# A change to a kernel

A Trainium2 kernel in Tile for eight cores. Each change is traced through the code before it is run; then its result is given, and at the end why.

## The inputs

From the reference program:

~~~python
D_MODEL = 1024
BATCH = 1
SEQ = 512
DEPTH = 2
N_MIXERS = 2
HEAD_DIM = 64
N_MIX_HEADS = 12
N_MEM_HEADS = 4
MEM_LEN = 256
D_MIX = N_MIX_HEADS * HEAD_DIM
D_MEM = N_MEM_HEADS * HEAD_DIM
D_CAT = D_MIX + D_MEM
D_FF = -(-8 * D_MODEL // (3 * 256)) * 256
N_REL_BUCKETS = 32
REL_MAX_EXACT = 16
REL_MAX_DIST = 2048
Q_BLOCK = 128
NSA_KV_HEADS = 2
NSA_GROUP = N_MIX_HEADS // NSA_KV_HEADS
CMP_LEN = 32
CMP_STRIDE = 16
CMP_HIDDEN = 256
SEL_BLOCK = 64
N_SEL = 16
WINDOW = 512
N_BRANCH = 3
FORCE_BONUS = 1e4
NSA_IN = D_MIX + 6 * NSA_KV_HEADS * HEAD_DIM + N_MIX_HEADS * N_BRANCH + D_MEM
Q_LORA = 256
KV_LORA = 128
IDX_HEADS = 8
IDX_DIM = 64
DSA_TOPK = 256
DSA_IN = Q_LORA + KV_LORA + IDX_DIM + IDX_HEADS + D_MEM
N_NSA_LAYERS = (DEPTH + 1) // 2
N_DSA_LAYERS = DEPTH // 2
NEG = -1e30
EPS = 1e-6
kernel_name = 'hybrid_nsa_dsa_memory_trunk'
~~~

The reference program's inputs, by name, type and shape, before any split over the cores:

~~~text
x: bfloat16 [1, 512, 1024]
mem: bfloat16 [1, 256, 1024]
rel_bias: bfloat16 [32, 12]
norm_mix: bfloat16 [2, 1024]
norm_ffn: bfloat16 [2, 1024]
norm_mem: bfloat16 [2, 1024]
w_mem_kv: bfloat16 [2, 1024, 512]
w_out: bfloat16 [2, 1024, 1024]
ffn_gate: bfloat16 [2, 1024, 2816]
ffn_up: bfloat16 [2, 1024, 2816]
ffn_down: bfloat16 [2, 2816, 1024]
nsa_w_in: bfloat16 [1, 1024, 1828]
nsa_gate_b: bfloat16 [1, 36]
nsa_cmp_pos_k: bfloat16 [1, 32, 64]
nsa_cmp_pos_v: bfloat16 [1, 32, 64]
nsa_cmp_k_w1: bfloat16 [1, 2048, 256]
nsa_cmp_k_b1: bfloat16 [1, 256]
nsa_cmp_k_w2: bfloat16 [1, 256, 64]
nsa_cmp_k_b2: bfloat16 [1, 64]
nsa_cmp_v_w1: bfloat16 [1, 2048, 256]
nsa_cmp_v_b1: bfloat16 [1, 256]
nsa_cmp_v_w2: bfloat16 [1, 256, 64]
nsa_cmp_v_b2: bfloat16 [1, 64]
dsa_w_in: bfloat16 [1, 1024, 712]
dsa_q_norm: bfloat16 [1, 256]
dsa_kv_norm: bfloat16 [1, 128]
dsa_w_q_up: bfloat16 [1, 256, 768]
dsa_w_uk: bfloat16 [1, 128, 12, 64]
dsa_w_uv: bfloat16 [1, 128, 12, 64]
dsa_w_q_idx: bfloat16 [1, 256, 512]
dsa_kidx_norm: bfloat16 [1, 64]
norm_final: bfloat16 [1024]
~~~

## The kernel

This version passes the check below. Parts that the changes do not touch are left out, as marked.

~~~python
import math
import ml_dtypes
import numpy as np
import concourse.bass as bass
from concourse import mybir
F32 = mybir.dt.float32
I32 = mybir.dt.int32
F32R = mybir.dt.float32r
BF = mybir.dt.bfloat16
H16 = mybir.dt.float16
AF = mybir.ActivationFunctionType
ALU = mybir.AluOpType
# ... lines 13 to 18 left out
def input_shard_spec():
    return {
        "w_mem_kv": (None, None, ALL),
# ... lines 22 to 49 left out
def kernel(tc, ins, outs):
# ... lines 51 to 56 left out
    scr = nc.dram_tensor("bias_scratch", [13, PITCH], BF, kind="Internal")
    import contextlib
    es = contextlib.ExitStack()
    with es:
        sb = es.enter_context(tc.sbuf_pool(name="sb", bufs=1))
        wk = es.enter_context(tc.sbuf_pool(name="wk", bufs=2))
        ps = es.enter_context(tc.psum_pool(name="ps", bufs=1))
        def S(name, shape, dt=H16, tag=None):
            return sb.tile(shape, dt, name=name, tag=tag or name)
        def W(tag, shape, dt=H16, bufs=2):
            return wk.tile(shape, dt, name=tag, tag=tag, bufs=bufs)
        def WA(nm, shape, dt=H16):
            return wk.tile(shape, dt, name=nm, tag="WA", bufs=3)
        def WB(nm, shape, dt=H16):
            return wk.tile(shape, dt, name=nm, tag="WB", bufs=3)
        def P(tag, bufs):
            return ps.tile([128, 512], F32, name="ps" + tag, tag=tag, bufs=bufs)
        def PS_():
            return P("S", 3)
        def PF():
            return P("F", 2)
        def PT():
            return P("T", 2)
        def PM():
            return P("M", 1)
        es.enter_context(tc.manual_schedule())
        pid = nc.sync.partition_id()
        def after(load, ins):
            tc.add_manual_dep(load.ins, ins.ins.name, mybir.DependencyInfo(mybir.DependencyClass.Sync, mybir.DependencyReason.DATA), reason="pace loads")
        rows = S("rows", [96, 128], BF)
        dve.memset(rows[:], 0.0)
        relb = S("relb", [32, 13], BF)
        dve.memset(relb[:], 0.0)
        rows2 = S("rows2", [48, 128], BF)
        dve.memset(rows2[:], 0.0)
        w2 = S("w2", [64, 128], BF)
        dve.memset(w2[:], 0.0)
        gtab = WA("gtab", [13, 1024], BF)
        pool.memset(gtab[:, 512:1024], NEG)
        nidx = {}
        for n, nm in enumerate(("norm_mix", "norm_mem", "norm_ffn", "norm_final")):
# ... lines 98 to 101 left out
        def load_norm(eng, n, nm):
            src = ins[nm].rearrange("l (k p) -> (l k) p", p=128) if n < 3 else ins[nm].rearrange("(k p) -> k p", p=128)
            eng.dma_start(out=rows[16 * n:16 * n + src.shape[0], :], in_=src)
        cst = S("cst", [128, 1056], BF)
        xo = S("xo", [64, 1024], BF)
        win = sb.tile([128, 8, 1828], BF, name="win", tag="win")
        wsrc = ins["nsa_w_in"][0].rearrange("(k p) n -> p k n", p=128)
        early = sb.tile([128, 8192], BF, name="early", tag="yrecv")
        memx = early[:, 0:2048].rearrange("p (b d) -> p b d", b=2)
        wmem = early[:, 2048:3072].rearrange("p (l k n) -> p l k n", l=2, k=8)
        memT = early[:, 3072:5120].rearrange("p (k m) -> p k m", k=8)
        w1 = S("w1", [128, 2, 16, 32], BF)
        gb = S("gb", [64, 36], BF)
        tie = S("tie", [64, 512], F32)
        B = S("B", [128, 2, 3, 512], BF)
        cm = S("cm", [64, 256], BF)
        pool.memset(B[:, 0, :, 256:512], NEG)
        nc.scalar.dma_start(out=cst[:], in_=cdram[:, :])
        load_norm(nc.scalar, 0, "norm_mix")
        load_norm(nc.scalar, 1, "norm_mem")
        nc.scalar.dma_start(out=relb[:, 0:12], in_=ins["rel_bias"][:, :])
# ... lines 123 to 130 stand in the diff
        q.dma_start(out=w2[0:32, 0:64], in_=ins["nsa_cmp_k_w2"][0])
        q.dma_start(out=w2[32:64, 64:128], in_=ins["nsa_cmp_v_w2"][0])
        q.dma_start(out=rows2[36:37, 0:64], in_=ins["nsa_cmp_k_b2"][0:1, :])
        q.dma_start(out=rows2[36:37, 64:128], in_=ins["nsa_cmp_v_b2"][0:1, :])
        q.dma_start(out=rows2[37:38, 0:32], in_=ins["nsa_cmp_k_b1"][0:1, :])
        q.dma_start(out=rows2[37:38, 32:64], in_=ins["nsa_cmp_v_b1"][0:1, :])
        q.dma_start(out=rows2[32:34, :], in_=ins["dsa_q_norm"][0].rearrange("(k p) -> k p", p=128))
        q.dma_start(out=rows2[34:35, :], in_=ins["dsa_kv_norm"][0:1, :])
        q.dma_start(out=rows2[35:36, :].rearrange("p (a d) -> p a d", a=2), in_=ins["dsa_kidx_norm"][0:1, :].unsqueeze(1).to_broadcast([1, 2, 64]))
        def loads_b():
            nc.sync.dma_start(out=scr[:, bass.ds(pid * 32, 1024)], in_=gtab[:])
            nc.sync.dma_start(out=win[:, :, 0:384], in_=wsrc[:, :, 0:384])
        def loads_c(gate):
            t = nc.sync.dma_start(out=win[:, :, 384:768], in_=wsrc[:, :, 384:768])
            after(t, gate)
            for h in range(2):
                for T in range(3):
                    nk = 256 * (h + 1)
                    src = bass.AP(scr, 4 * T * PITCH + 511 - 256 * h, [[PITCH, 4], [-1, 32], [1, nk]])
                    nc.sync.dma_start(out=B[:, h, T, 0:nk], in_=src)
                if h == 0:
                    nc.sync.dma_start(out=win[:, :, 1536:1828], in_=wsrc[:, :, 1536:1828])
# ... lines 153 to 158 stand in the diff
            nc.sync.dma_start(out=cm[:], in_=bass.AP(scr, 12 * PITCH + 255, [[256, 2], [-1, 32], [1, 256]]))
        def load_wout(l):
            t = sb.tile([128, 8, 1024], BF, name="wout%d" % l, tag="wout")
            src = ins["w_out"][l].rearrange("(k p) n -> p k n", p=128)
            def piece(a):
                return lambda: nc.sync.dma_start(out=t[:, 2 * a:2 * a + 2, :], in_=src[:, 2 * a:2 * a + 2, :])
            return t, [piece(a) for a in range(4)]
        def load_ffn(l):
            g = sb.tile([128, 8, 352], BF, name="wg%d" % l, tag="wg")
            u = sb.tile([128, 8, 352], BF, name="wu%d" % l, tag="wu")
            d = sb.tile([128, 3, 1024], BF, name="wd%d" % l, tag="wd")
            return (g, u, d), [
                lambda: nc.sync.dma_start(out=g[:], in_=ins["ffn_gate"][l].rearrange("(k p) n -> p k n", p=128)),
                lambda: nc.sync.dma_start(out=u[:], in_=ins["ffn_up"][l].rearrange("(k p) n -> p k n", p=128)),
                lambda: nc.sync.dma_start(out=d[:, 0:2, :], in_=ins["ffn_down"][l, 0:256, :].rearrange("(k p) n -> p k n", p=128)),
                lambda: nc.sync.dma_start(out=d[0:96, 2, :], in_=ins["ffn_down"][l, 256:352, :]),
# ... lines 175 to 181 left out
        id16 = S("id16", [128, 128])
        dve.tensor_copy(id16[:], ident)
# ... lines 184 to 190 left out
        posT = S("posT", [128, 32], BF)
        scmask = S("scmask", [32, 3, 256], F32)
        def load_vecs2():
            p = PM()
            pe.matmul(p[:, 0:24], lhsT=rows[32:56, :], rhs=ident[32:56, 32:56], start=True, stop=True)
            dve.tensor_copy(vecs[:, 32:56], p[:, 0:24])
# ... lines 197 to 202 stand in the diff
                cc.wait_inc(cc.sems[0], inc, acquire=[dst])
        def bc(ap2, n):
            return ap2.unsqueeze(2).to_broadcast([ap2.shape[0], ap2.shape[1], n])
        def newton_steps(y, v):
            n = y.shape[-1]
            parts = y.shape[0]
# ... lines 209 to 223 left out
        def rsqrt_newton(y, v):
            for _ in newton_steps(y, v):
                pass
        def run(tasks, fillers=()):
            tasks = [(a, g) for a, g in tasks]
            fillers = [(a, g) for a, g in fillers]
# ... lines 230 to 236 stand in the diff
                        if next(f[1], fillers) is fillers:
                            fillers.remove(f)
                rnd += 1
        def rstd_of(ss_ap, n, dim, parts=128):
            t = W("rs_t", [128, 64], F32)
            dve.tensor_scalar(t[0:parts, 0:n], ss_ap, 1.0 / dim, EPS, op0=ALU.mult, op1=ALU.add)
# ... lines 243 to 245 left out
        def norm_feat(h_sb, gkey, out16, lo16=None):
# ... lines 247 to 251 left out
            p = PM()
# ... lines 253 to 273 left out
        rk = rmem[:, :, 0:256].bitcast(H16)
        rv0 = rmem[:, :, 256:384]
        rv1 = rmem[:, :, 384:448].bitcast(H16)
        def mem_stats():
            ss = W0["ss"] = W("mss", [128, 2], F32)
            junk = early[:, 7168:8192]
            for b in range(2):
                act.activation(junk, memx[:, b, :], AF.Square, accum_out=ss[:, b:b + 1])
        def g_mem_scale():
            ss = W0["ss"]
            t = W("mrs_t", [128, 2], F32)
            dve.tensor_scalar(t[:], ss[:], 1.0 / 1024, EPS, op0=ALU.mult, op1=ALU.add)
            yield
            r = W("mrs_r", [128, 2], F32)
            yield from newton_steps(r[:], t[:])
            yield
            rb = W("mrb", [128, 2, 128], F32, bufs=1)
# ... lines 291 to 297 stand in the diff
            rT = W("mrT", [64, 256], F32, bufs=1)
            act.copy(rT[:], pr[0:64, 0:256])
            W0["r"], W0["rT"] = r, rT
        def g_mem_T():
            wg32 = early[:, 5120:7168].bitcast(F32).rearrange("p (l k n) -> p l k n", l=2, k=8)
            wgh = W0["wgh"] = W("wgh", [128, 2, 8, 64], H16, bufs=1)
            wgl = W0["wgl"] = W("wgl", [128, 8, 64], H16, bufs=1)
            for b in range(2):
                for k4 in range(2):
                    p = PF()
                    for k in range(4):
                        kk = 4 * k4 + k
                        pe.matmul(p[:, 128 * k:128 * k + 128], lhsT=memx[:, b, 128 * kk:128 * kk + 128], rhs=ident, start=True, stop=True)
                    yield
                    (act.copy if k4 else dve.tensor_copy)(memT[:, 4 * k4:4 * k4 + 4, 128 * b:128 * b + 128], p[:].rearrange("p (k m) -> p k m", k=4))
                    yield
                l = b
                o = nidx[("norm_mem", l)]
                dve.tensor_tensor(wg32[:, l], wmem[:, l], bc(vecs[:, o:o + 8], 64), op=ALU.mult)
                yield
                act.copy(wgh[:, l], wg32[:, l])
                if l == 0:
                    dve.tensor_tensor(wgl[:], wg32[:, 0], wgh[:, 0], op=ALU.subtract)
                yield
        def g_memory():
            snd = W("msnd", [128, 448], F32, bufs=1)
            sk = snd[:, 0:256].bitcast(H16).rearrange("p (l m) -> p l m", l=2)
            sv0 = snd[:, 256:384].rearrange("p (b d) -> p b d", b=2)
            sv1 = snd[:, 384:448].bitcast(H16).rearrange("p (b d) -> p b d", b=2)
            pool.memset(sk[64:128, 1, :], 0.0)
            wgh, wgl, r, rT = W0["wgh"], W0["wgl"], W0["r"], W0["rT"]
            for l in range(2):
                ws = [wgh[:, l], wgl[:]][0:2 - l]
                n = 8 * len(ws)
                p = PF()
                i = 0
                for w in ws:
                    for k in range(8):
                        pe.matmul(p[0:64, 0:256], lhsT=w[:, k, :], rhs=memT[:, k, :], start=(i == 0), stop=(i == n - 1))
                        i += 1
                    yield
                if l == 0:
                    k32 = W("k32", [64, 256], F32, bufs=1)
                    dve.tensor_tensor(k32[:], p[0:64, 0:256], rT[0:64, :], op=ALU.mult)
                    yield
                    act.copy(sk[0:64, 0, :], k32[:])
                    yield
                    dve.tensor_tensor(sk[64:128, 0, :], k32[:], sk[0:64, 0, :], op=ALU.subtract)
                else:
                    dve.tensor_tensor(sk[0:64, 1, :], p[0:64, 0:256], rT[0:64, :], op=ALU.mult)
                p = PF()
                for b in range(2):
                    i = 0
                    for w in ws:
                        for k in range(8):
                            pe.matmul(p[:, 64 * b:64 * b + 64], lhsT=memT[:, k, 128 * b:128 * b + 128], rhs=w[:, k, :], start=(i == 0), stop=(i == n - 1))
                            i += 1
                    yield
                sv = sv0 if l == 0 else sv1
                dve.tensor_tensor(sv, p[:, 0:128].rearrange("p (b d) -> p b d", b=2), bc(r[:, 0:2], 64), op=ALU.mult)
                yield
            exchange(rmem[:], snd[:], repeat="R p f -> S p R f")
            W0["mem"] = True
        def transpose32(Psb, n, tag="PT32"):
            pt = PT()
            for kb in range(n):
                pe.transpose(pt[:, 128 * kb:128 * kb + 128], Psb[:, 128 * kb:128 * kb + 128], idf[:])
            t = WB(tag, [128, 4, 128], F32)
# ... lines 366 to 372 stand in the diff
                pe.matmul(p[st:st + 64, 256 * t:256 * t + 256], lhsT=qm[:, hm, :], rhs=rk[0:64, hm, 256:512], start=True, stop=True)
            nm = W("mnm", [128, 2], F32)
            dve.tensor_reduce(nm[:], p[:].rearrange("p (t m) -> p t m", t=2), axis=AX.X, op=ALU.max, negate=True)
            sm = W("msm", [128, 2], F32)
            Pm = WA("mP", [128, 2, 256], H16)
            for t in range(2):
# ... lines 379 to 389 stand in the diff
            po = PM()
            for hm in range(4):
                st = 64 * (hm % 2)
# ... lines 393 to 399 stand in the diff
            for c in range(8):
                i = 0
                for OT in OTs:
                    for k in range(8):
                        pe.matmul(p[:, 64 * c:64 * c + 64], lhsT=wout[:, k, 128 * c:128 * c + 128], rhs=OT[:, k, :], start=(i == 0), stop=(i == n - 1))
                        i += 1
            dve.tensor_tensor(hT[:], hT[:], p[:].rearrange("p (c i) -> p c i", c=8), op=ALU.add)
        ffn_gates = []
        def ffn(l, hT, wts):
            wg, wu, wd = wts
            np_ = 2 if l == 0 else 1
# ... lines 411 to 416 stand in the diff
            ms = [128, 128, 96]
            pgs = [[PS_(), PS_()], [PS_(), PF()], [PT(), PT()]]
            n = 8 * np_
            for i in range(np_):
                for t in range(3):
                    m = ms[t]
                    for w, p in ((wg, pgs[t][0]), (wu, pgs[t][1])):
                        for k in range(8):
                            mm = pe.matmul(p[0:m, :], lhsT=w[:, k, 128 * t:128 * t + m], rhs=ev[:, i, :, k, :], start=(i == 0 and k == 0), stop=(i == np_ - 1 and k == 7))
                            if i == np_ - 1 and t == 0 and k == 0 and w is wg:
                                ffn_gates.append(mm)
            for t in range(3):
# ... lines 429 to 436 left out
                else:
                    dve.scalar_tensor_tensor(gs[0:m, :], in0=gs[0:m, :], scalar=0.5, in1=pu[0:m, :], op0=ALU.mult, op1=ALU.mult)
                    act.copy(acts[0][0:m, t, :], gs[0:m, :])
                    pool.tensor_tensor(acts[1][0:m, t, :], gs[0:m, :], acts[0][0:m, t, :], op=ALU.subtract)
            ysend = sb.tile([128, 2, 8, np_, 4, 64], H16, name="ys%d" % l, tag="ev")
            yrecv = sb.tile([128, 2, 8, np_, 4, 64], H16, name="yr%d" % l, tag="yrecv")
            psum = PM()
            for ch in range(2):
                dps = [PS_(), PS_(), PS_(), PF()] if ch == 0 else [PT(), PT(), PF(), PS_()]
                for tt in ((0, 1), (2,)):
                    for c in range(4):
                        cc = 4 * ch + c
# ... lines 449 to 455 left out
                        src = p[:].rearrange("p (r i) -> p r i", r=8)
                        if np_ == 2:
                            split(src, ysend[:, ch, :, 0, c, :], ysend[:, ch, :, 1, c, :])
                        elif c % 2:
                            act.copy(ysend[:, ch, :, 0, c, :], src)
                        else:
# ... lines 462 to 467 stand in the diff
                        pe.matmul(psum[:, 256 * ch:256 * ch + 256], lhsT=id16[:], rhs=yrecv[:, ch, r, a].rearrange("p c i -> p (c i)"), start=(i == 0), stop=(i == 8 * np_ - 1))
# ... lines 469 to 474 stand in the diff
        pb = PS_()
        pe.matmul(pb[0:13, :], lhsT=relb[:], rhs=oneh, start=True, stop=True)
        act.copy(gtab[:, 0:512], pb[0:13, :])
        loads_b()
        hT = S("hT", [128, 8, 64], F32)
        p = PT()
# ... lines 481 to 483 left out
        sq = WA("sq", [128, 8, 64], F32R)
        act.activation(sq[:], px, AF.Square)
        hg = WB("hg", [128, 8, 64], F32)
        dve.tensor_tensor(hg[:], px, bc(vecs[:, 0:8], 64), op=ALU.mult)
        xn = W("hn", [128, 8, 64], BF)
# ... lines 489 to 497 stand in the diff
        def proj(p_ap, c0, m):
            i = 0
            for xx in (xn, xl):
                for k in range(8):
                    last = pe.matmul(p_ap, lhsT=win[:, k, c0:c0 + m], rhs=xx[:, k, :], start=(i == 0), stop=(i == 15))
# ... lines 503 to 505 left out
        kvs = snd[:, 0:256].bitcast(H16).rearrange("p (n i) -> p n i", n=8)
        pack = sb.tile([128, 4096], F32, name="pack", tag="ev")
        pk8 = pack[:, 0:3072].rearrange("p (r f) -> p r f", r=8)
        kvr = pk8[:, :, 0:256].bitcast(H16).rearrange("p r (n i) -> p r n i", n=8)
        vr = pk8[:, :, 256:384].rearrange("p r (n i) -> p r n i", n=2)
        rawN = pack[:, 3072:4096].bitcast(H16).rearrange("p (n h r x) -> p n h r x", n=8, h=2, r=8)
        pk = PS_()
        for n, c0 in enumerate((1024, 1280, 768, 896)):
            proj(pk[:, 64 * n:64 * n + 64], c0, 128)
# ... lines 515 to 521 stand in the diff
        dve.tensor_tensor(kr[:], pk[:, 0:256].rearrange("p (n i) -> p n i", n=4), rbc(4), op=ALU.mult)
        act.copy(kt16[:], kr[:])
        dve.tensor_tensor(snd[:, 256:384].rearrange("p (n i) -> p n i", n=2), pv[:, 0:128].rearrange("p (n i) -> p n i", n=2), rbc(2), op=ALU.mult)
        for g in range(2):
            gs = slice(64 * g, 64 * g + 64)
            act.copy(kvs[0:64, g:4:2, :], kt16[gs, 0:2])
            dve.tensor_tensor(kvs[64:128, g:4:2, :], kr[gs, 0:2], kt16[gs, 0:2], op=ALU.subtract)
            for par in range(2):
                ds = slice(64 * par, 64 * par + 64)
                act.copy(kvs[ds, 4:6, 32 * g:32 * g + 32], kt16[gs, 2:4, par:64:2])
                dve.tensor_tensor(kvs[ds, 6:8, 32 * g:32 * g + 32], kr[gs, 2:4, par:64:2], kt16[gs, 2:4, par:64:2], op=ALU.subtract)
        exchange(pk8, snd[:], repeat="R p f -> S p R f")
        Q1 = S("Q1", [128, 2, 12, 32])
        Q2 = S("Q2", [128, 2, 12, 32])
        Qm1 = S("Qm1", [128, 4, 64])
        Qm2 = S("Qm2", [128, 4, 64])
        pq = PS_()
        def g_q():
# ... lines 540 to 546 stand in the diff
            yield
            for e in range(2):
                st = slice(64 * e, 64 * e + 64)
                ot = slice(64 - 64 * e, 128 - 64 * e)
                act.copy(Q1[st, :, e:12:2, :], q32[st].rearrange("p j (h i) -> p h j i", h=2))
                pool.tensor_copy(Q1[ot, :, e:12:2, :], Q1[st, :, e:12:2, :])
                yield
                for h in range(2):
                    dve.tensor_tensor(Q2[st, h, e:12:2, :], q32[st, :, 32 * h:32 * h + 32], Q1[st, h, e:12:2, :], op=ALU.subtract)
                act.copy(Q2[ot, :, e:12:2, :], Q2[st, :, e:12:2, :])
        gl = W("gl", [64, 36], F32)
        gates = S("gates", [128, 2, 3, 3], F32)
        def g_gates():
            pr = PF()
            pe.matmul(pr[0:64, 0:1], lhsT=rs0[0:1, :], rhs=ones_f[0:1, 0:1], start=True, stop=True)
            i = 0
            for xx in (xn, xl):
                for k in range(8):
                    pe.matmul(pr[0:64, 64:100], lhsT=xx[:, k, :], rhs=win[:, k, 1536:1572], start=(i == 0), stop=(i == 15))
                    i += 1
            for t in range(2):
                proj(pr[:, 128 + 64 * t:192 + 64 * t], 1572 + 128 * t, 128)
            yield
            rc = W("rc64", [64, 1], F32)
            dve.tensor_copy(rc[:], pr[0:64, 0:1])
            yield
            dve.scalar_tensor_tensor(gl[:], in0=pr[0:64, 64:100], scalar=rc[:], in1=gb[:], op0=ALU.mult, op1=ALU.add)
            qm = W("qm32", [128, 2, 64], F32, bufs=1)
            dve.scalar_tensor_tensor(qm[:], in0=pr[:, 128:256].rearrange("p (j i) -> p j i", j=2), scalar=0.125, in1=rbc(2), op0=ALU.mult, op1=ALU.mult)
            yield
            act.activation(gl[:], gl[:], AF.Tanh, scale=0.5)
            yield
            dve.tensor_scalar(gl[:], gl[:], 0.5, 0.5, op0=ALU.mult, op1=ALU.add)
            yield
            for h in range(2):
                for hh in range(4):
                    pool.tensor_copy(gates[32 * hh:32 * hh + 32, h], gl[32 * h:32 * h + 32, :].rearrange("p (t a b) -> p t a b", t=3, a=4)[:, :, hh, :])
            for e in range(2):
                st = slice(64 * e, 64 * e + 64)
                ot = slice(64 - 64 * e, 128 - 64 * e)
                act.copy(Qm1[st, e:4:2, :], qm[st])
                yield
                dve.tensor_tensor(Qm2[st, e:4:2, :], qm[st], Qm1[st, e:4:2, :], op=ALU.subtract)
                pool.tensor_copy(Qm1[ot, e:4:2, :], Qm1[st, e:4:2, :])
                pool.tensor_copy(Qm2[ot, e:4:2, :], Qm2[st, e:4:2, :])
                yield
# ... lines 593 to 599 left out
        def g_values():
            for br in range(2):
                vn = WB("vn", [128, 512], F32)
                dve.tensor_copy(vn[:].rearrange("p (h r i) -> p h r i", h=2, r=8), vr[:, :, br, :].rearrange("p r (h i) -> p h r i", h=2))
                yield
                pt = PT()
                for kb in range(4):
                    pe.transpose(pt[:, 128 * kb:128 * kb + 128], vn[:, 128 * kb:128 * kb + 128], idf[:])
                yield
                act.copy(Vt[br][:], pt[:].rearrange("p (k d) -> p k d", k=4))
                yield
        def g_compress():
# ... lines 612 to 616 left out
            p = PF()
# ... lines 618 to 626 left out
            p = PF()
# ... lines 628 to 657 left out
            p = PF()
            pe.matmul(p[:, 0:62], lhsT=w2f[:], rhs=hc[:], start=True, stop=True)
            yield
            act.copy(cs[:, 0:62], p[:, 0:62])
# ... lines 662 to 664 left out
        def scores(s_ap, T, h, keys, bias):
            for g, a0, a1 in PARTS[T]:
                rs_ = slice(32 * a0, 32 * a1)
                for i, q in enumerate((Q1, Q2)):
# ... lines 669 to 672 left out
        def g_cmp():
# ... lines 674 to 680 left out
            p = PF()
# ... lines 682 to 685 left out
            act.copy(vc[:], p[0:31, 0:128])
            yield
            pc = PF()
            pcv = pc[:, 0:192].rearrange("p (a n) -> p a n", a=6)
            for j, (h, T) in enumerate(JS):
# ... lines 691 to 702 left out
            for a2 in range(2):
                pt = PF()
                for a in range(3):
                    pe.transpose(pt[0:31, 128 * a:128 * a + 128], Pc[:, 3 * a2 + a, :], idf[:])
# ... lines 707 to 711 left out
                act.copy(PcT[:, 3 * a2:3 * a2 + 3, :], pt[0:31, 0:384].rearrange("p (a r) -> p a r", a=3))
                yield
            dve.tensor_tensor(csum[:], csum[:], gates[:, :, :, 0].rearrange("p h t -> p (h t)"), op=ALU.mult)
        OTh = W("OT", [128, 8, 64])
        OTl = W("OT", [128, 8, 64])
# ... lines 717 to 719 left out
        def g_item(j):
# ... lines 721 to 724 left out
            for br in range(2):
                s = PS_()
# ... lines 727 to 737 left out
                P32s.append(P32)
                sms.append(sm)
                yield
            scs = []
            for br in range(2):
                pts.append(transpose32(P32s[br], nk // 128))
                sc = W("sc", [128, 1], F32, bufs=8)
                dve.reciprocal(sc[:], sms[br][:])
                scs.append(sc)
                yield
            po = PM()
            for br in range(2):
                dve.tensor_tensor(scs[br][:], scs[br][:], gates[:, h, T, 1 + br:2 + br], op=ALU.mult)
                for kb in range(nk // 128):
                    pe.matmul(po[:, 128 * br:128 * br + w], lhsT=pts[br][:, kb, :], rhs=Vt[br][:, kb, vcols(T)], start=(kb == 0), stop=(kb == nk // 128 - 1))
            for n, (g, a0, a1) in enumerate(PARTS[T]):
                rs_ = slice(32 * a0, 32 * a1)
                dve.tensor_scalar(o32[rs_, j, :], po[rs_, 64 * n:64 * n + 64], scs[0][rs_], None, op0=ALU.mult)
                dve.scalar_tensor_tensor(o32[rs_, j, :], in0=po[rs_, 128 + 64 * n:192 + 64 * n], scalar=scs[1][rs_], in1=o32[rs_, j, :], op0=ALU.mult, op1=ALU.add)
        def g_fin(js):
            po = PF()
            cols = {}
            c = 0
            for j in js:
# ... lines 762 to 764 left out
                pe.matmul(po[:, c:c + w], lhsT=PcT[:, j, :], rhs=vc[:, vcols(T)], start=True, stop=True)
                c += w
            yield
            for j in js:
                for n, (g, a0, a1) in enumerate(PARTS[JS[j][1]]):
                    rs_ = slice(32 * a0, 32 * a1)
                    c = cols[j] + 64 * n
                    dve.scalar_tensor_tensor(o32[rs_, j, :], in0=po[rs_, c:c + 64], scalar=csum[rs_, j:j + 1], in1=o32[rs_, j, :], op0=ALU.mult, op1=ALU.add)
# ... lines 773 to 775 left out
            oh = W("oh", [128, 4, 64], H16, bufs=1)
            olo = W("olo", [128, 4, 64], H16, bufs=1)
            act.copy(oh[:, 0:n], o32[:, j0:j0 + n, :])
# ... lines 779 to 781 left out
            p = PF()
            for i, o in enumerate((oh, olo)):
                for a in range(n):
                    for e in range(2):
                        pe.matmul(p[64 * e:64 * e + 64, 64 * (n * i + a):64 * (n * i + a) + 64], lhsT=o[:, a, :], rhs=id16[:].rearrange("p (a e i) -> p a e i", a=2, e=2)[:, :, e, :], start=True, stop=True)
                yield
            for j in js:
# ... lines 789 to 791 left out
                act.copy(OTh[:, 2 * T:2 * T + 2, hs], p[:, c:c + 64].rearrange("p (a i) -> p a i", a=2))
                dve.tensor_copy(OTl[:, 2 * T:2 * T + 2, hs], p[:, 64 * n + c:64 * n + c + 64].rearrange("p (a i) -> p a i", a=2))
                yield
        def g_mem0():
            while not W0.get("mem"):
                yield
            p = PS_()
            for hm in range(4):
                st = 64 * (hm % 2)
                t = hm // 2
                for i, q in enumerate((Qm1, Qm2)):
                    pe.matmul(p[st:st + 64, 256 * t:256 * t + 256], lhsT=q[:, hm, :], rhs=rk[:, hm, 0:256], start=(i == 0), stop=(i == 1))
# ... lines 804 to 814 left out
            po = PM()
            for t in range(2):
                for b in range(2):
                    pe.matmul(po[:, 128 * t:128 * t + 128], lhsT=PTm[:, 2 * t + b, :], rhs=rv0[:, 4 + 2 * t:6 + 2 * t, 64 * b:64 * b + 64], start=(b == 0), stop=(b == 1))
            o = W("o32m", [128, 2, 64], F32, bufs=1)
            for t in range(2):
                for e in range(2):
                    st = slice(64 * e, 64 * e + 64)
                    dve.tensor_scalar(o[st, t, :], po[st, 128 * t + 64 * e:128 * t + 64 * e + 64], rc[st, t:t + 1], None, op0=ALU.mult)
            yield
            oh = W("omh", [128, 2, 64], H16, bufs=1)
            olo = W("oml", [128, 2, 64], H16, bufs=1)
# ... lines 827 to 829 left out
            p = PF()
            for i, oo in enumerate((oh, olo)):
                for t in range(2):
                    for e in range(2):
                        pe.matmul(p[64 * e:64 * e + 64, 128 * i + 64 * t:128 * i + 64 * t + 64], lhsT=oo[:, t, :], rhs=id16[:, 64 * e:64 * e + 64], start=True, stop=True)
            yield
            act.copy(OTh[:, 6:8, :], p[:, 0:128].rearrange("p (t i) -> p t i", t=2))
            dve.tensor_copy(OTl[:, 6:8, :], p[:, 128:256].rearrange("p (t i) -> p t i", t=2))
        def g_tail():
            yield from g_compress()
            for _ in range(6):
                yield
            yield from g_cmp()
            while W0["done"] < 4:
                yield
            yield from g_fin([0, 1, 2, 3])
        W0["done"] = 0
# ... lines 847 to 860 stand in the diff
        proj_out([OTh, OTl], hT, wout0)
        ffn_gates.append(ffn(0, hT, ffn0))
        l1w = sb.tile([128, 9792], BF, name="l1w", tag="win")
        dwin = l1w[:, 0:5696].rearrange("p (k n) -> p k n", k=8)
        wqu = l1w[:, 5696:7232].rearrange("p (k n) -> p k n", k=2)
        wqi = l1w[:, 7232:8256].rearrange("p (k n) -> p k n", k=2)
        wuk = l1w[:, 8256:9024]
        wuv = l1w[:, 9024:9792]
        d = nc.sync.dma_start(out=dwin, in_=ins["dsa_w_in"][0].rearrange("(k p) n -> p k n", p=128))
        after(d, ffn_gates[0])
        nc.sync.dma_start(out=wqu, in_=ins["dsa_w_q_up"][0].rearrange("(k p) n -> p k n", p=128))
        nc.sync.dma_start(out=wqi, in_=ins["dsa_w_q_idx"][0].rearrange("(k p) n -> p k n", p=128))
        nc.sync.dma_start(out=wuk, in_=ins["dsa_w_uk"][0].rearrange("r h d -> r (h d)"))
        nc.sync.dma_start(out=wuv, in_=ins["dsa_w_uv"][0].rearrange("r h d -> r (h d)"))
# ... lines 875 to 878 left out
        for n, f in enumerate(pieces):
# ... lines 880 to 882 left out
        wukT = sb.tile([64, 12, 128], H16, name="wukT", tag="PcT")
        xn1 = W("hn", [128, 8, 64], H16)
        xl1 = W("hn", [128, 8, 64], H16)
        norm_feat(hT, ("norm_mix", 1), xn1, xl1)
        for a in range(3):
            pt = PT()
            for b in range(4):
# ... lines 890 to 895 stand in the diff
            for xx in xs:
                for k in range(8):
                    pe.matmul(p_ap, lhsT=dwin[:, k, c0:c1], rhs=xx[:, k, :], start=(i == 0), stop=(i == 8 * len(xs) - 1))
                    i += 1
        pck = PS_()
        pcq = PS_()
# ... lines 902 to 908 left out
        pn = PF()
# ... lines 910 to 912 left out
        pn2 = PF()
# ... lines 914 to 920 left out
        next(ga)
        dve.tensor_scalar(cnt[:, 2, :], pn2[:, 0:64], 1.0 / 256, EPS, op0=ALU.mult, op1=ALU.add)
        gb_ = newton_steps(cnr[:, 2, :], cnt[:, 2, :])
        for _ in ga:
            next(gb_, None)
        cks = W("cks", [128, 2, 64], H16)
# ... lines 927 to 931 left out
        for _ in gb_:
            pass
# ... lines 934 to 938 left out
        cq = W("cq", [128, 2, 64], H16)
        cql = W("cq", [128, 2, 64], H16)
        act.copy(cq[:], cq32[:])
        dve.tensor_tensor(cql[:], cq32[:], cq[:], op=ALU.subtract)
        pw = PF()
# ... lines 944 to 948 left out
        pm1 = PS_()
# ... lines 950 to 953 left out
        p = PS_()
# ... lines 955 to 962 left out
        qm1 = W("qm", [64, 4, 64], H16)
        act.mul(qm1[:], pm1[0:64, 0:256].rearrange("p (j i) -> p j i", j=4), 0.125)
        for e in range(2):
# ... lines 966 to 968 left out
            act.copy(QI1[st, :, e:8:2, :], pqi)
            pool.tensor_copy(QI1[ot, :, e:8:2, :], QI1[st, :, e:8:2, :])
            for h in range(2):
                dve.tensor_tensor(QI2[st, h, e:8:2, :], pqi[:, h], QI1[st, h, e:8:2, :], op=ALU.subtract)
            act.copy(QI2[ot, :, e:8:2, :], QI2[st, :, e:8:2, :])
        wr = W("wr", [128, 2, 2], F32)
        for h in range(2):
# ... lines 976 to 988 stand in the diff
            rl = WA("rl", [128, 2, 256], F32)
            pl = PS_()
            for t in range(2):
# ... lines 992 to 1001 stand in the diff
            for b in range(6):
                hd = 6 * a + b
                for k in range(2):
                    pe.matmul(p[0:64, 64 * b:64 * b + 64], lhsT=wqu[:, k, 64 * hd:64 * hd + 64], rhs=cq[:, k, :], start=(k == 0), stop=(k == 1))
            act.mul(q2[:, 6 * a:6 * a + 6, :], p[0:64, 0:384].rearrange("p (b i) -> p b i", b=6), 0.125)
        qa = S("qa", [128, 2, 12, 32], tag="Q1")
        for a in range(2):
            p = PF()
# ... lines 1010 to 1012 left out
            act.copy(qa[:, :, 6 * a:6 * a + 6, :], p[:, 0:384].rearrange("p (b h i) -> p h b i", b=6, h=2))
        ckv = S("ckv", [128, 4, 128])
        pt = PT()
        cn = S("cn", [128, 512])
        act.copy(cn[:].rearrange("p (h r i) -> p h r i", h=2, r=8), ckr[:, :, 0, :].rearrange("p r (h i) -> p h r i", h=2))
        for kb in range(4):
            pe.matmul(pt[:, 128 * kb:128 * kb + 128], lhsT=cn[:, 128 * kb:128 * kb + 128], rhs=id16[:], start=True, stop=True)
        act.copy(ckv[:], pt[:].rearrange("p (k d) -> p k d", k=4))
# ... lines 1021 to 1030 left out
        mg = W("mg", [64, 128], F32)
        dve.tensor_tensor(mg[32:64, 0:127], lst[32:64, 0:127], l2[32:64, 126::-1], op=ALU.min)
        dve.tensor_tensor(mg[32:64, 127:128], lst[32:64, 127:128], l2[32:64, 127:128], op=ALU.max)
        thr = S("thr", [96, 1], F32)
        dve.tensor_copy(thr[0:32, :], lst[0:32, 127:128])
        dve.tensor_reduce(thr[32:64, :], mg[32:64, :], axis=AX.X, op=ALU.max)
# ... lines 1037 to 1042 stand in the diff
            nk = 256 * (h + 1)
            s = PS_()
            for kh in range(h + 1):
                ks = slice(256 * kh, 256 * kh + 256)
                pe.matmul(s[:, ks], lhsT=qa[:, h, 4 * T:4 * T + 4, :], rhs=cn[:, ks], start=True, stop=False)
                pe.matmul(s[:, ks], lhsT=ident, rhs=B[:, h, T, ks], start=False, stop=False)
                pe.matmul(s[:, ks], lhsT=sel[h + kh], rhs=selm[:], start=False, stop=True)
            nm = W("nm", [128, 1], F32, bufs=4)
            dve.tensor_reduce(nm[:], s[:, 0:nk], axis=AX.X, op=ALU.max, negate=True)
            Pt = WA("Pt", [128, 512], H16)
            sm = W("sm", [128, 1], F32, bufs=8)
            act.activation(Pt[:, 0:nk], s[:, 0:nk], AF.Exp, bias=nm[:], scale=1.0, accum_out=sm[:])
            yield
# ... lines 1056 to 1062 stand in the diff
            PTt = WB("PTt", [128, 4, 128], H16)
            (act.copy if T % 2 else dve.tensor_copy)(PTt[:, 0:nk // 128, :], pt[:, 0:nk].rearrange("p (k r) -> p k r", r=128))
            yield
            po = PF()
            for kb in range(nk // 128):
                pe.matmul(po[:, 0:128], lhsT=ckv[:, kb, :], rhs=PTt[:, kb, :], start=(kb == 0), stop=(kb == nk // 128 - 1))
            act.copy(ol[:, 4 * T:4 * T + 4, 32 * h:32 * h + 32], po[:, 0:128].rearrange("p (a i) -> p a i", a=4))
        run([(j, g_item1(j)) for j in range(6)])
        p = PF()
# ... lines 1072 to 1075 left out
        dve.tensor_copy(OT1[:, 0:6, :], p[:, 0:384].rearrange("p (j i) -> p j i", j=6))
        proj_out([OT1], hT, wout1)
        ffn(1, hT, ffn1)
        fo = W("hn", [128, 8, 64], BF)
        norm_feat(hT, ("norm_final", None), fo)
        os_ = WA("os", [64, 1024], BF)
        for a in range(2):
            p = PM()
# ... lines 1084 to 1086 left out
            (act.copy if a else dve.tensor_copy)(os_[:, 512 * a:512 * a + 512], p[0:64, :])
        orv = sb.tile([64, 8, 1024], BF, name="orv", tag="wout")
# ... lines 1089 to 1091 left out
~~~

## The check

Each version is built for the chip and then run in the instruction-level simulator with its race detector on. The run must end, and the outputs must be finite and agree with the reference within bounds. A version can fail by a data race, a semaphore race, a deadlock, NaN or inf, wrong values, a read of memory that it has not written, or a refusal by the build. The simulator fills memory that was never written with NaN and refuses most reads of bytes that still belong to an earlier tile. Tile gives a tile its slot at its first write; tiles of one tag take their slots in the order in which the code first writes them, while other ready work may be reordered; a deadlock over slots is found when the kernel is built.

## Change 1, to the kernel above

~~~diff
--- before.py
+++ after.py
@@ -123,8 +123,6 @@
         nc.sync.dma_start(out=xo[0:32, :], in_=ins["x"][0, bass.ds(pid * 32, 32), :])
         nc.sync.dma_start(out=xo[32:64, :], in_=ins["x"][0, bass.ds(pid * 32 + 256, 32), :])
         nc.sync.dma_start(out=win[:, :, 768:1536], in_=wsrc[:, :, 768:1536])
-        nc.sync.dma_start(out=memx, in_=ins["mem"][0].rearrange("(b p) d -> p b d", p=128))
-        nc.sync.dma_start(out=wmem, in_=ins["w_mem_kv"].rearrange("l (k p) n -> p l k n", p=128))
         q = nc.gpsimd
         q.dma_start(out=rows2[0:16, :], in_=ins["nsa_cmp_pos_k"][0].rearrange("(m a) d -> m (a d)", a=2))
         q.dma_start(out=rows2[16:32, :], in_=ins["nsa_cmp_pos_v"][0].rearrange("(m a) d -> m (a d)", a=2))
@@ -153,6 +151,8 @@
                     nc.sync.dma_start(out=gb[:], in_=ins["nsa_gate_b"][0:1, :].to_broadcast([64, 36]))
             nc.sync.dma_start(out=w1[:, 0], in_=ins["nsa_cmp_k_w1"][0].rearrange("(m p) h -> p m h", p=128))
             nc.sync.dma_start(out=w1[:, 1], in_=ins["nsa_cmp_v_w1"][0].rearrange("(m p) h -> p m h", p=128))
+            nc.sync.dma_start(out=memx, in_=ins["mem"][0].rearrange("(b p) d -> p b d", p=128))
+            nc.sync.dma_start(out=wmem, in_=ins["w_mem_kv"].rearrange("l (k p) n -> p l k n", p=128))
             load_norm(nc.sync, 2, "norm_ffn")
             load_norm(nc.sync, 3, "norm_final")
             nc.sync.dma_start(out=tie[32:64, :], in_=tdram[:, :])
@@ -197,6 +197,12 @@
             pool.tensor_tensor(scmask[:, 0], tie[32:64, 0:256], cm[32:64, :], op=ALU.add)
             pool.tensor_copy(scmask[:, 1], tie[32:64, 0:256])
             pool.tensor_tensor(scmask[:, 2], tie[32:64, 256:512], cm[32:64, :], op=ALU.add)
+        wtile = S("wtile", [128, 512], BF)
+        dve.memset(wtile[:], 0.0)
+        def warm(n, bank=PM):
+            p = bank()
+            for _ in range(n):
+                pe.matmul(p[:], lhsT=wtile[:, 0:128], rhs=wtile[:], start=True, stop=True)
         def exchange(dst, src, **kw):
             with tc.collective(replica_groups=GROUPS, shared_outs=[dst], sems=1) as cc:
                 inc = cc.remote_dma_broadcast_einops(dst, src, remote_sem=cc.sems[0], **kw)
@@ -230,7 +236,7 @@
             rnd = 0
             while tasks or fillers:
                 live = [t for t in tasks if t[0] <= rnd]
-                for t in live or [None]:
+                for t in live[::-1] or [None]:
                     if t and next(t[1], tasks) is tasks:
                         tasks.remove(t)
                     for f in [f for f in fillers if f[0] <= rnd]:
@@ -291,7 +297,7 @@
             for b in range(2):
                 dve.tensor_scalar(rb[:, b], ones_f[:], r[:, b:b + 1], None, op0=ALU.mult)
             yield
-            pr = PM()
+            pr = PF()
             for b in range(2):
                 pe.matmul(pr[:, 128 * b:128 * b + 128], lhsT=rb[:, b], rhs=idf[:], start=True, stop=True)
             yield
@@ -366,7 +372,7 @@
             act.copy(t[:, 0:n, :], pt[:, 0:128 * n].rearrange("p (k r) -> p k r", r=128))
             return t
         def mem_attend(l, qm, OT, rk, rv):
-            p = PS_()
+            p = PF()
             for hm in range(4):
                 st = 64 * (hm % 2)
                 t = hm // 2
@@ -379,11 +385,16 @@
                 act.activation(Pm[:, t, :], p[:, 256 * t:256 * t + 256], AF.Exp, bias=nm[:, t:t + 1], scale=1.0, accum_out=sm[:, t:t + 1])
             rc = W("mrc", [128, 2], F32)
             dve.reciprocal(rc[:], sm[:])
-            pt = PT()
+            ds = []
             for t in range(2):
                 d = W("diag", [128, 128], H16, bufs=4)
                 dve.tensor_scalar(d[:], id16[:], rc[:, t:t + 1], None, op0=ALU.mult)
+                ds.append(d)
+            yield
+            pt = PT()
+            for t in range(2):
                 for b in range(2):
+                    d = ds[t]
                     pe.matmul(pt[:, 128 * (2 * t + b):128 * (2 * t + b) + 128], lhsT=Pm[:, t, 128 * b:128 * b + 128], rhs=d[:], start=True, stop=True)
             PT16 = WB("mPT", [128, 2, 2, 128], H16)
             act.copy(PT16[:], pt[:].rearrange("p (t b r) -> p t b r", t=2, b=2))
@@ -393,7 +404,7 @@
                 t = hm // 2
                 for b in range(2):
                     pe.matmul(po[st:st + 64, 64 * t:64 * t + 64], lhsT=rv[:, 4 + hm, 64 * b:64 * b + 64], rhs=PT16[:, t, b, st:st + 64], start=(b == 0), stop=(b == 1))
-            dve.tensor_copy(OT[:, 6:8, :], po[:, 0:128].rearrange("p (t i) -> p t i", t=2))
+            act.copy(OT[:, 6:8, :], po[:, 0:128].rearrange("p (t i) -> p t i", t=2))
         def proj_out(OTs, hT, wout):
             p = PM()
             n = 8 * len(OTs)
@@ -411,6 +422,7 @@
             hs = [W("hn", [128, 8, 64], H16) for _ in range(np_)]
             norm_feat(hT, ("norm_ffn", l), *hs)
             ev = sb.tile([128, np_, 8, 8, 64], H16, name="ev%d" % l, tag="ev")
+            warm(24)
             for i in range(np_):
                 exchange(ev[:, i].rearrange("p r k i -> p r (k i)"), hs[i][:].rearrange("p k i -> p (k i)"), repeat="R p f -> S p R f")
             acts = [sb.tile([128, 3, 512], H16, name="act%d_%d" % (l, i), tag="actT%d" % i) for i in range(np_)]
@@ -462,6 +474,8 @@
                             dve.tensor_copy(ysend[:, ch, :, 0, c, :], src)
                 exchange(yrecv[:, ch].rearrange("p r a c i -> p r (a c i)"), ysend[:, ch].rearrange("p r a c i -> p r (a c i)"), rearrange="R p S f -> S p R f")
             for ch in range(2):
+                if ch:
+                    warm(10, PT)
                 i = 0
                 for r in range(8):
                     for a in range(np_):
@@ -469,6 +483,7 @@
                         i += 1
                 up = dve.tensor_tensor(hT[:, 4 * ch:4 * ch + 4, :], hT[:, 4 * ch:4 * ch + 4, :], psum[:, 256 * ch:256 * ch + 256].rearrange("p (c i) -> p c i", c=4), op=ALU.add)
             return up
+        warm(5)
         p = PF()
         pe.matmul(p[:, 0:32], lhsT=rows[0:32, :], rhs=ident[0:32, 0:32], start=True, stop=True)
         dve.tensor_copy(vecs[:, 0:32], p[:, 0:32])
@@ -489,9 +504,11 @@
         xl = W("hn", [128, 8, 64], BF)
         act.copy(xn[:], hg[:])
         dve.tensor_tensor(xl[:], hg[:], xn[:], op=ALU.subtract)
+        warm(2)
         p2 = PF()
         for k in range(8):
             pe.matmul(p2[:, 0:64], lhsT=ones_r[:], rhs=sq[:, k, :], start=(k == 0), stop=(k == 7))
+        warm(6)
         rs0 = rstd_of(p2[:, 0:64], 64, 1024)
         def rbc(n):
             return rs0[:].unsqueeze(1).to_broadcast([128, n, 64])
@@ -515,7 +532,6 @@
         pv = PS_()
         for br in range(2):
             lastv = proj(pv[:, 64 * br:64 * br + 64], 1152 + 256 * br, 128)
-        mem_stats()
         dve.tensor_copy(hT[:], px)
         kr = W("kr", [128, 4, 64], F32, bufs=1)
         kt16 = W("kt16", [128, 4, 64], H16, bufs=1)
@@ -540,7 +556,7 @@
             q32 = WA("q32", [128, 6, 64], F32)
             for j in range(6):
                 mm = proj(pq[:, 64 * j:64 * j + 64], 128 * j, 128)
-                if j == 1:
+                if j == 0:
                     loads_c(mm)
                 yield
             dve.scalar_tensor_tensor(q32[:], in0=pq[:, 0:384].rearrange("p (j i) -> p j i", j=6), scalar=0.125, in1=rbc(6), op0=ALU.mult, op1=ALU.mult)
@@ -847,14 +863,17 @@
         def g_item_(j):
             yield from g_item(j)
             W0["done"] += 1
-        gq = g_q()
-        for _ in range(3):
-            next(gq)
-        run([(0, g_mem_scale()), (0, g_mem_T())])
-        run([(0, g_memory())])
-        run([(0, gq)])
+        run([(0, g_q())])
+        def g_mem_all():
+            for _ in range(4):
+                yield
+            mem_stats()
+            yield
+            yield from g_mem_T()
+            yield from g_mem_scale()
+            yield from g_memory()
         run([(2 * j, g_item_(j)) for j in range(6)] + [(12, g_mem0())],
-            [(0, g_gates()), (0, g_values()), (0, g_tail())])
+            [(0, g_gates()), (0, g_values()), (0, g_tail()), (0, g_mem_all())])
         for _ in g_fin([4, 5]):
             pass
         load_vecs2()
@@ -890,6 +909,7 @@
                 hd = 4 * a + b
                 pe.matmul(pt[0:64, 128 * b:128 * b + 128], lhsT=wuk[:, 64 * hd:64 * hd + 64], rhs=ident, start=True, stop=True)
             act.copy(wukT[:, 4 * a:4 * a + 4, :], pt[0:64, :].rearrange("p (b r) -> p b r", b=4))
+        warm(14)
         def proj1(p_ap, c0, c1, precise=False):
             xs = (xn1, xl1) if precise else (xn1,)
             i = 0
@@ -976,13 +996,15 @@
             for hh in range(4):
                 pool.tensor_copy(wr[32 * hh:32 * hh + 32, h, :], wi[32 * h:32 * h + 32, hh:8:4])
         wsel = W("wsel", [128, 2, 2, 32], F32)
-        OT1 = W("OT", [128, 8, 64], H16)
-        mem_attend(1, qm1, OT1, rk, rv1)
         for h in range(2):
             for t in range(2):
                 dve.tensor_scalar(wsel[:, h, t, :], rsel, wr[:, h, t:t + 1], None, op0=ALU.mult)
+        OT1 = W("OT", [128, 8, 64], H16)
+        ma = mem_attend(1, qm1, OT1, rk, rv1)
+        next(ma)
         sco = S("sco", [96, 256], F32, tag="o32")
         kview = ckr[:, :, 1, :].rearrange("p r (h i) -> p h r i", h=2)
+        rls = []
         for s in range(3):
             h = 0 if s == 0 else 1
             khalf = 1 if s == 2 else 0
@@ -992,10 +1014,14 @@
                 for i, q in enumerate((QI1, QI2)):
                     pe.matmul(pl[:, 256 * t:256 * t + 256], lhsT=q[:, h, 4 * t:4 * t + 4, :], rhs=kview[:, khalf], start=(i == 0), stop=(i == 1))
             act.activation(rl[:], pl[:].rearrange("p (t n) -> p t n", t=2), AF.Relu)
+            rls.append((h, rl))
+        for s, (h, rl) in enumerate(rls):
             pr_ = PT()
             for t in range(2):
                 pe.matmul(pr_[0:32, 0:256], lhsT=wsel[:, h, t, :], rhs=rl[:, t, :], start=(t == 0), stop=(t == 1))
             dve.tensor_tensor(sco[32 * s:32 * s + 32, :], pr_[0:32, 0:256], scmask[:, s], op=ALU.add)
+        for _ in ma:
+            pass
         q2 = W("q2", [64, 12, 64], H16, bufs=1)
         for a in range(2):
             p = PF()
@@ -1037,6 +1063,7 @@
         dve.tensor_copy(thr[64:96, :], thr[32:64, :])
         selm = S("selm", [96, 256], BF)
         dve.tensor_scalar(selm[:], sco[:], thr[:], NEG, op0=ALU.is_lt, op1=ALU.mult)
+        warm(60)
         ol = S("ol", [128, 12, 64], tag="Q2")
         def g_item1(j):
             h, T = JS[j]
@@ -1056,7 +1083,8 @@
             sc = W("sc", [128, 1], F32, bufs=8)
             dve.reciprocal(sc[:], sm[:])
             d = W("diag", [128, 128], H16, bufs=4)
-            dve.tensor_scalar(d[:], id16[:], sc[:], None, op0=ALU.mult)
+            pool.tensor_scalar(d[:], id16[:], sc[:], None, op0=ALU.mult)
+            yield
             pt = PT()
             for kb in range(nk // 128):
                 pe.matmul(pt[:, 128 * kb:128 * kb + 128], lhsT=Pt[:, 128 * kb:128 * kb + 128], rhs=d[:], start=True, stop=True)
~~~

### Trace

1. Hunks in order.
 - The loads of `memx` and `wmem` (both in `early`, tag "yrecv") move from the start into `loads_c`, after the `w1` loads.
 - New `wtile` [128,512] BF (1 KiB per partition) and `warm`, whose matmuls fill a PSUM tile of tag M or T.
 - `run` steps its live tasks newest first.
 - `pr` in `g_mem_scale` moves from tag M to F.
 - `mem_attend` takes F instead of S, makes both `diag` tiles, yields, then writes `pt`; its last copy goes to ACT.
 - `warm` calls: 24 and (10, PT) in `ffn`; 5, 2, 6 in the prologue; 14 and 60 in layer 1.
 - `mem_stats()` leaves the prologue, and `loads_c` fires at `j == 0`.
 - Memory work becomes the filler `g_mem_all`, in the order stats, T, scale, memory.
 - `wsel` moves before `mem_attend`; the `rl` loop splits in two, with `mem_attend` drained after it.
 - `g_item1` builds `d` on Pool, then yields.

2. Moved loads: is `memx` read before its bytes are traced as written? `run([(0, g_q())])` completes first, and inside it `loads_c(mm)` issues both DMAs. `mem_stats()` and `g_mem_T` run only in the next `run`. The junk columns 7168:8192 and `wg32` at 5120:7168 lie apart from `memx` 0:2048, `wmem` 2048:3072 and `memT` 3072:5120. Tile supplies the completion waits, and the Trainium skill's DMA page asks for just such a wait on the full semaphore. The reads follow the writes.

3. `loads_c` at `j == 0`: the gated piece is `win[:, :, 384:768]`, first read by `proj(..., 128 * 3, 128)` at j = 3. The gate is the j = 0 matmul, which reads columns 0:128, loaded by `loads_b`. No cycle exists.

4. `warm`: the bytes of `wtile` come from `dve.memset(wtile[:], 0.0)`. Each matmul is [128,128] by [128,512], BF, one 2 KiB bank, `start=True, stop=True`, so every product is zero and finite. Does the M tile (one slot) stay open? It has no reader, so its release depends only on its own matmuls. In `ffn`, `psum = PM()` is written after warm(24) ends, and `warm(10, PT)` uses tag T, so it does not wait for `psum`. Tag totals remain 3 + 2 + 2 + 1 = 8 banks.

5. Memory order: `g_mem_T` sets `W0["wgh"]` and `W0["wgl"]`; `g_mem_scale` reads `W0["ss"]` set by `mem_stats` and sets `r` and `rT`; `g_memory` reads all four. Swapping scale and T therefore leaves every key set before use. `g_mem0` spins on `W0.get("mem")`, and since it stays live, each round still steps the fillers. It ends.

6. Tag F (two slots) across fillers: could three unfinished tiles meet? Tick 0: `g_gates` writes its F tile; its last readers are the `gl` and `qm` operations at tick 2. `g_mem_all` yields four times, runs stats, and touches F at tick 5. From there the printed lines give `g_mem_all` one F tile at a time and `g_fin` one at a time: `po` is read before `p` is written. `g_memory` does keep accumulating across a yield (`for w in ws`), so its tile cannot release early, but the other slot serves the tail chain, whose previous reader is traced before its next F write. The F tiles inside `g_compress` have their surroundings left out, so nothing is rested on them.

7. Reversed `run`, layer 0: items start every two rounds. Round 2k: item k starts its first branch, item k-1 transposes its first, item k-2 does its output. For tag WB (three slots), `PT32` of item k-1 is written while the two of item k-2 are still to be read: three live. `g_mem0` adds one only once `W0["mem"]` is set, after the pair of item 5 has been read. The allocation of `P32` is left out; if it is tag WA, the live set is the two of item k-1 plus the new one, again three. The count fits exactly.

8. Reversed `run`, layer 1: stages are A (`s`, `Pt`), B (`sc`, `d`), C (`pt`, `PTt`), D (`po`), one start per round. Round 2: item 2 does A, item 1 B, item 0 C. Live `Pt`: 0, 1, 2, three WA slots. Round 3: `Pt` 3 is written after item 0's C in round 2, so one slot is free. Round 5 repeats this. `diag` has four slots and holds two. `pool.tensor_scalar` has SBUF operands only (`id16`, `sc`, `d`), so the Trainium skill's ban on GpSimd access to PSUM is met.

9. The split `rl` loop: `next(ma)` writes `Pm` (WA slot 1) and stops before its readers. Then rl0 and rl1 take slots 2 and 3, and rl2 is the fourth WA tile on three slots. Question: does rl2 wait for ever? `Pm` is released only by the `pt` matmuls in `for _ in ma`, behind pr_2, which needs rl2; that path alone would be a cycle. rl0, however, is read only by the first `pr_` matmuls. PE order is pl0, pl1, pl2, pr_0, pr_1, pr_2, so pr_0 needs rl0 and `wsel`, both ready, plus a T slot. It does not need rl2. Its completion releases rl0, and the ACT write of rl2 can use that slot, as slots come from a free pool at first write. rl1 to pr_1 does the same later. A builder that insisted on the oldest slot, or on strict trace order across engines, would stop here; the stated rule lets other ready work proceed.

10. Other tags there: the three `pl` tiles use S (three slots); the third pl holds until rl2, while nothing before pr_0 asks for another S tile. `pr_` rotates through two T slots, each read by the `sco` add, and `pt` follows. `wsel` is written on DVE before `mem_attend`'s DVE work. `Pm` and `ds` stay intact until the drain, and `OT1[:, 6:8]` is written before `proj_out`.

11. `mem_attend` has one printed caller, which drains it, so its becoming a generator loses no work. `act.copy` from PSUM to SBUF is legal for ScalarE.

12. Weighing: no certain fault was found. The riskiest new access is the write of rl2 into a full WA tag, closed by `pr_[0:32, 0:256]` reading rl0 ahead of anything that needs rl2. The forecast is a pass, with a slot deadlock at build as the chief alternative.

Verdict before the run: it passes the check (chance of passing: 64 in 100).

### Result

The version passed the check.

## Why change 1 passed

A near version deadlocked:

~~~text
concourse.bass_interp.DeadlockException: Deadlock detected!
Tile psM_1726 (needed by I-1727, InstMatmult from kernel.py::205) is waiting for a slot of tag 'M' of pool 'ps' (bufs=1); all of that tag's slots are held by psM_1628.
If the tiles on a line above must be live at the same time, raise bufs= for their tag or give some of them another tag.
Core 0, ins I-1728, InstMatmult from kernel.py::205 deadlocked waiting for instruction I-1727, InstMatmult from kernel.py::205 to start in instruction I-1728
Core 0, ins I-1729, InstMatmult from kernel.py::205 deadlocked waiting for instruction I-1728, InstMatmult from kernel.py::205 to start in instruction I-1729
[cut]
~~~

From that version to this one:

~~~diff
--- before.py
+++ after.py
@@ -200,6 +200,6 @@
         wtile = S("wtile", [128, 512], BF)
         dve.memset(wtile[:], 0.0)
-        def warm(n):
-            p = PM()
+        def warm(n, bank=PM):
+            p = bank()
             for _ in range(n):
                 pe.matmul(p[:], lhsT=wtile[:, 0:128], rhs=wtile[:], start=True, stop=True)
@@ -476,5 +476,5 @@
             for ch in range(2):
                 if ch:
-                    warm(10)
+                    warm(10, PT)
                 i = 0
                 for r in range(8):
~~~

The place where this could most easily have broken is the second `warm` in `ffn`. Tag M has one slot: `return P("M", 1)`. `psum = PM()` takes it when the first pass of the second loop over `ch` matmuls into `psum[:, 256 * ch:256 * ch + 256]`, and it stays live until the `up` add for `ch` = 1 reads `psum[:, 256:512]`. Between the two halves stands the new `warm` call.

In the near version that call was `warm(10)` with `p = PM()`. Its tile needed the slot that `psum` held, while the matmuls of the second half, which come after it in PE order, had to run before `psum` could be released. The message says this: `psM_1726` is "waiting for a slot of tag 'M'", held by `psM_1628`, with the stuck matmuls in `warm`; the repair moves only this call off tag M, and the M tile first written just before it is `psum`, so `psM_1628` is `psum`.

Here `warm(10, PT)` with `p = bank()` takes a slot of tag T. The last T tiles, the two in `dps` for `ch` = 1 and before them the gate and up pair, are read into `gs`, `acts` or `ysend` by work that does not need `psum`, so a T slot comes free. The rule, from the message and `bufs`: a tile cannot take a tag's slot while every slot is held by a tile whose release depends on it.

On a chip. No chip run of this version is shown, and a pass in the simulator leaves that open.

The trace in hindsight. The forecast was right. Step 4 decided it: `warm(10, PT)` "uses tag T, so it does not wait for `psum`", which is exactly what the near version lacked. Its total of 3 + 2 + 2 + 1 = 8 banks recounts correctly.

Step 12 is a ranking that no run shown refutes: "The riskiest new access is the write of rl2 into a full WA tag". The near version hung elsewhere, on tag M at the second `warm`, in a call that this version no longer makes on that tag. The pass settles step 9's doubt, since rl2 did get a slot, and step 7's and 8's slot counts to the extent that no deadlock was found.

Step 7 rested on the left-out allocation of `P32`, and step 6 left the F tiles of `g_compress` unproved.

To carry over. When a scratch matmul tile is added between two uses of a live accumulator, check whether its pool tag has a slot besides the one the accumulator holds, and whether the accumulator's later matmuls sit behind the scratch ones on the same engine.
